# A change to a kernel

A Trainium2 kernel in Tile. Each change is traced through the code before it is run; then its result is given, and at the end why.

## The inputs

From the reference program:

~~~python
D_MODEL = 1024
BATCH = 1
SEQ = 128
DEPTH = 1
DEC_BATCH = 1
DEC_SEQ = 512
PAST_LEN = 128
GRID_W = 64
N_DIR = 2
D_LRU = 1024
LRU_HEADS = 16
LRU_BLOCK = D_LRU // LRU_HEADS
CONV_W = 4
LRU_C = 8.0
D_S5 = 512
S5_GROUP = 16
S5_GROUPS = D_S5 // S5_GROUP
S5_STATE = 64
D_FF = 2816
EPS = 1e-6
kernel_name = "hybrid_rglru_s5_diffusion_step"
~~~

The reference program's inputs, by name, type and shape:

~~~text
x_prompt: float32 [1, 128, 1024]
x_sample: float32 [1, 512, 1024]
c: float32 [1, 1024]
state_lru: float32 [1, 1, 2, 1024]
state_s5_re: float32 [1, 1, 2, 32, 64]
state_s5_im: float32 [1, 1, 2, 32, 64]
c_ctx: float32 [1024]
w_mod: float32 [1, 1024, 6144]
b_mod: float32 [1, 6144]
g_pre_mix: float32 [1, 1024]
g_post_mix: float32 [1, 1024]
g_pre_ffn: float32 [1, 1024]
g_post_ffn: float32 [1, 1024]
w_in: float32 [1, 1024, 2560]
conv_w: float32 [1, 4, 1024]
conv_b: float32 [1, 1024]
lru_w_r: float32 [1, 2, 16, 64, 64]
lru_b_r: float32 [1, 2, 1024]
lru_w_i: float32 [1, 2, 16, 64, 64]
lru_b_i: float32 [1, 2, 1024]
lru_lambda: float32 [1, 2, 1024]
s5_a_re: float32 [1, 2, 32, 64]
s5_a_im: float32 [1, 2, 32, 64]
s5_log_dt: float32 [1, 2, 32]
s5_b_re: float32 [1, 2, 32, 64, 16]
s5_b_im: float32 [1, 2, 32, 64, 16]
s5_c_re: float32 [1, 2, 32, 16, 64]
s5_c_im: float32 [1, 2, 32, 16, 64]
s5_d: float32 [1, 512]
s5_w_glu: float32 [1, 512, 512]
s5_b_glu: float32 [1, 512]
w_proj_lru: float32 [1, 1024, 1024]
w_proj_s5: float32 [1, 512, 1024]
w_gate: float32 [1, 1024, 2048]
b_gate: float32 [1, 2048]
w_out: float32 [1, 1024, 1024]
w_ff_in: float32 [1, 1024, 5632]
w_ff_out: float32 [1, 2816, 1024]
~~~

## The kernel

This version passes the check below. Parts that the changes do not touch are left out, as marked.

~~~python
import math
from contextlib import ExitStack
import concourse.bass as bass
import concourse.tile as tile
from concourse import mybir
from concourse.masks import make_identity
from concourse._compat import with_exitstack
F32 = mybir.dt.float32
F32R = mybir.dt.float32r
AF = mybir.ActivationFunctionType
ALU = mybir.AluOpType
PSUM = bass.MemoryType.PSUM
DRAM = bass.MemoryType.DRAM
D = 1024
KD = D // 128
NP = 128
NS = 512
T = NP + NS
HT = T // 2
TW = 648
TS = T + 2
GRID_W = 64
NCH = 81
D_S5 = 512
G5 = 32
N5 = 64
H5 = 16
DFF = 2816
KFF = DFF // 128
EPS = 1e-6
DBG = {}
@with_exitstack
def hybrid_step_kernel(ctx: ExitStack, tc: tile.TileContext, A, y_prompt, y_sample, o_lru, o_re, o_im):
    nc = tc.nc
    PE, ACT, DVE, POOL, SP = nc.tensor, nc.scalar, nc.vector, nc.gpsimd, nc.sync
    ctx.enter_context(tc.manual_schedule())
    cp = ctx.enter_context(tc.tile_pool(name="const", bufs=1, side="left"))
# ... lines 38 to 44 stand in the diff
    def act(out, in_, func, **kw):
        ACT.activation(out=out, in_=in_, func=func, **kw)
    def mm(out, lhsT, rhs, start, stop):
        PE.matmul(out, lhsT=lhsT, rhs=rhs, start=start, stop=stop, skip_group_check=True)
    def psq(name):
        return ps.tile([128, 1024], F32, tag="q", name=name)
    def ttile(name, shape=(128, TW), dt=F32, pool=None):
        return (pool or tp).tile(list(shape), dt, tag="t", name=name)
    def dump(name, ap):
        if name in DBG:
            SP.dma_start(out=DBG[name], in_=ap)
    ident = cp.tile([128, 128], F32, name="ident")
    make_identity(nc, ident)
    halfpi = cp.tile([128, 1], F32, name="halfpi")
    POOL.memset(halfpi, math.pi / 2)
    def transpose(out, in_):
        k = in_.shape[0]
        PE.transpose(out, in_, ident[0:k, 0:k])
    def warm(func):
        act(cp.tile([128, 2], F32, tag="shift", bufs=2, name="warm")[:, 0:1], halfpi, func)
    def keep_busy(n):
        q = psq("busy")
        for _ in range(n):
            transpose(q[:, 0:128], ident)
    units = []
    state = {"fetched": 0, "split": 0, "cap": 2}
    def unit(src, shape, split=True):
        units.append({"src": src, "shape": list(shape), "split": split})
        return len(units) - 1
    def fetch_to(n):
        while state["fetched"] < min(n, state["cap"]):
            u = units[state["fetched"]]
            pool, tag, bufs = u.get("rawpool", (wp, "raw", 4))
            u["raw"] = pool.tile(u["shape"], F32, tag=tag, bufs=bufs, name="raw")
            SP.dma_start(out=u["raw"], in_=u["src"])
            state["fetched"] += 1
    def split_next(eng=None, lo_eng=None, late=None):
        while state["split"] < len(units):
            i = state["split"]
            u = units[i]
            state["split"] += 1
            if not u["split"]:
                continue
            fetch_to(i + 1)
            pool, bufs = u.get("pool", (wp, 3))
            u["hi"] = pool.tile(u["shape"], F32R, tag="wh", bufs=bufs, name="wh")
            u["lo"] = pool.tile(u["shape"], F32R, tag="wl", bufs=bufs, name="wl")
            if eng is None:
                act(u["hi"], u["raw"], AF.Copy)
            else:
                eng.tensor_copy(out=u["hi"], in_=u["raw"])
            if late is None:
                tt(u["lo"], u["raw"], u["hi"], ALU.subtract, lo_eng)
            else:
                late.append(lambda: tt(u["lo"], u["raw"], u["hi"], ALU.subtract))
            fetch_to(i + 5)
            return True
        return False
    def use(i, ahead=2, eng=None):
        while True:
            done = [j for j in range(state["split"], len(units)) if units[j]["split"]]
            nxt = done[0] if done else len(units)
            n_ahead = sum(units[j]["split"] for j in range(i + 1, nxt))
            if nxt > i and (n_ahead >= ahead or not done):
                break
            split_next(eng)
        return units[i]["hi"], units[i]["lo"]
    def split_act(hi, lo, src, hi_eng="act", lo_eng=None):
        if hi_eng == "act":
            act(hi, src, AF.Copy)
        else:
            hi_eng.tensor_copy(out=hi, in_=src)
        tt(lo, src, hi, ALU.subtract, lo_eng)
    def mtile(q, w, x, ks, first=True, last=True, halves=(0, 1), ht=HT):
        n = len(ks)
        for a, k in enumerate(ks):
            wh, wl = w[a]
            xh, xl = x[k]
            for b, (ww, xx) in enumerate(((wh, xh), (wh, xl), (wl, xh))):
                for h in halves:
                    e = xx.shape[-1] if h else ht
                    mm(q[:, 512 - ht + h * ht:512 - ht + e], ww, xx[:, h * ht:e],
                       first and a == 0 and b == 0, last and a == n - 1 and b == 2)
    def wblocks(i, n=KD, c0=0, ahead=2, eng=None):
        hi, lo = use(i, ahead, eng)
        return [(hi[:, k, c0:c0 + 128], lo[:, k, c0:c0 + 128]) for k in range(n)]
    def colmajor(w, c0, n=128):
        return w[:, c0:c0 + n].rearrange("(k p) c -> p k c", p=128)
    w_in, w_gate, w_mod = A["w_in"][0], A["w_gate"][0], A["w_mod"][0]
    w_plru, w_ps5, w_out = A["w_proj_lru"][0], A["w_proj_s5"][0], A["w_out"][0]
    w_ffi, w_ffo, w_glu = A["w_ff_in"][0], A["w_ff_out"][0], A["s5_w_glu"][0]
    U_XS = [unit(colmajor(w_in, 2048 + m * 128), (128, KD, 128)) for m in range(4)]
    U_G, U_MOD = [], {1: [], 2: []}
    def mod_units(g, k):
        for a in range(2):
            c0 = g * 2048 + a * 1024
            U_MOD[g].append(unit(w_mod[k * 128:(k + 1) * 128, c0:c0 + 1024], (128, 1024), split=False))
    GO = [m for m in range(16) if m != 7] + [7]
    for m in range(15):
        U_G.append(unit(colmajor(w_gate, GO[m] * 128), (128, KD, 128)))
        if 6 <= m < 14:
            mod_units(1, m - 6)
    U_XA, U_GA = [], []
    U_GLU = None
    for c in range(0, 8, 2):
        for j in range(2):
            U_XA.append(unit(colmajor(w_in, (c + j) * 128), (128, KD, 128)))
        for j in range(2):
            U_GA.append(unit(colmajor(w_in, 1024 + (c + j) * 128), (128, KD, 128)))
            if c + j == 0:
                U_GLU = [unit(w_glu[:, m * 256:m * 256 + 256].rearrange("(k p) c -> p k c", p=128), (128, 4, 256))
                         for m in range(2)]
    U_PS = [unit(w_ps5[:, m * 256:m * 256 + 256].rearrange("(k p) c -> p k c", p=128), (128, 4, 256))
            for m in range(2)]
    U_G.append(unit(colmajor(w_gate, GO[15] * 128), (128, KD, 128)))
    U_PS += [unit(w_ps5[:, m * 256:m * 256 + 256].rearrange("(k p) c -> p k c", p=128), (128, 4, 256))
             for m in range(2, 4)]
    U_PL, U_WO = [], []
    for m in range(16):
        if 2 <= m < 10:
            mod_units(2, m - 2)
        if m < 8:
            U_PL.append(unit(colmajor(w_plru, m * 128), (128, KD, 128)))
        else:
# ... lines 169 to 176 stand in the diff
    s5 = s5p.__enter__()
    stp = tc.tile_pool(name="start", bufs=1, side="right")
    st = stp.__enter__()
    crow = ttile("crow")[0:16, 0:128]
    SP.dma_start(out=crow[0:8], in_=A["c_ctx"].rearrange("(k p) -> k p", p=128))
    SP.dma_start(out=crow[8:16], in_=A["c"][0].rearrange("(k p) -> k p", p=128))
    lr = st.tile([64, N5], F32, name="lr")
    li = st.tile([64, N5], F32, name="li")
    ldt = st.tile([64, 1], F32, name="ldt")
    ACT.dma_start(out=ldt, in_=A["s5_log_dt"][0].rearrange("d (g o) -> (d g) o", o=1))
    ACT.dma_start(out=lr, in_=A["s5_a_re"][0].rearrange("d g p -> (d g) p"))
    ACT.dma_start(out=li, in_=A["s5_a_im"][0].rearrange("d g p -> (d g) p"))
    def htile(name, dt, n):
        return hp.tile([128, KD * TS], dt, tag="H", name=name)[:, 0:n]
    xall = htile("xall", F32, 5 * D).rearrange("p (i c) -> p i c", i=5)
    ball = htile("ball", F32, 5 * D)
    br = ball[0:64, 0:3072].rearrange("p (a b) -> p a b", a=3)
    B2 = ball[:, 3072:5120].rearrange("p (a b c) -> p a b c", a=2, c=H5)
    for i in range(5):
        SP.dma_start(out=xall[:, i], in_=A["x_prompt"][0] if i == 0 else A["x_sample"][0, (i - 1) * 128:i * 128, :])
    for i, nm in enumerate(("s5_b_re", "s5_b_im", "s5_b_re")):
        POOL.dma_start(out=br[:, i, :], in_=A[nm][0].rearrange("d g p h -> (d g) (p h)"))
    rows = ttile("rows")
    vrow, h0row, srow, brow = rows[:, 0:128], rows[0:64, 128:256], rows[0:16, 256:384], rows[0:56, 384:512]
    POOL.dma_start(out=brow[0:48], in_=A["b_mod"][0].rearrange("(k p) -> k p", p=128))
    POOL.dma_start(out=brow[48:56], in_=A["g_pre_mix"][0].rearrange("(k p) -> k p", p=128))
    VOFF = {}
    off = 0
    DVE.memset(vrow, 0.0)
    for name, n in (("g_pre_ffn", 8), ("conv_w", 32), ("conv_b", 8), ("s5_d", 4),
                    ("s5_b_glu", 4), ("b_gate", 16), ("lru_b_r", 16), ("lru_b_i", 16), ("lru_lambda", 16)):
        src = A[name][0]
        if len(src.shape) == 2:
            src = src.rearrange("a (k p) -> (a k) p", p=128)
        else:
            src = src.rearrange("(k p) -> k p", p=128)
        POOL.dma_start(out=vrow[off:off + n], in_=src)
        VOFF[name] = off
        off += n
    POOL.dma_start(out=srow, in_=A["state_lru"][0, 0].rearrange("d (k p) -> (d k) p", p=128))
    POOL.dma_start(out=h0row[0:32], in_=A["state_s5_re"][0, 0].rearrange("d (g a) p -> (d g) (a p)", a=2))
    POOL.dma_start(out=h0row[32:64], in_=A["state_s5_im"][0, 0].rearrange("d (g a) p -> (d g) (a p)", a=2))
    wm = {}
    def wm_load(a, k, tag):
        t = wp.tile([128, 1024], F32, tag=tag, bufs=4 if tag == "raw" else 3, name="wm")
        SP.dma_start(out=t, in_=w_mod[k * 128:(k + 1) * 128, a * 1024:(a + 1) * 1024])
        wm[a, k] = t
    for k, tag in enumerate(("raw", "raw", "wh", "wl", "wh", "wl", "wh", "wl")):
        wm_load(1, k, tag)
    fetch_to(2)
# ... lines 227 to 230 left out
    DVE.scalar_tensor_tensor(out=ct_, in0=ct_, scalar=1.0, in1=crow, op0=ALU.add, op1=ALU.mult)
    q = psq("q_c")
    transpose(q[:, 0:16], ct_)
    DVE.tensor_scalar(out=cst[:, :, 0:2], in0=q[:, 0:16].rearrange("p (s k) -> p k s", s=2), scalar1=0.5,
                      scalar2=None, op0=ALU.mult)
    brv = br.rearrange("r c (p h) -> r h c p", h=H5)
    qb = []
    for i in range(2):
        q = psq("q_b")
        for h in range(H5):
            transpose(q[:, h * 64:(h + 1) * 64], brv[:, h, i:i + 2, :])
        qb.append(q)
# ... lines 243 to 248 left out
    DVE.tensor_scalar(out=R(R_LRD), in0=lr, scalar1=dt, scalar2=None, op0=ALU.mult)
    DVE.tensor_scalar(out=R(R_LID), in0=li, scalar1=dt, scalar2=None, op0=ALU.mult)
    act(R(R_MAG), R(R_LRD), AF.Exp)
    MAGIC = 12582912.0
    DVE.tensor_scalar(out=R(R_N), in0=R(R_LID), scalar1=1.0 / (2 * math.pi), scalar2=MAGIC,
                      op0=ALU.mult, op1=ALU.add)
    DVE.tensor_scalar(out=R(R_N), in0=R(R_N), scalar1=-MAGIC, scalar2=None, op0=ALU.add)
    prev = R(R_LID)
    for cw in (6.28125, 1.9350051879882812e-3, 3.0199159819567e-7):
        DVE.scalar_tensor_tensor(out=R(R_RED), in0=R(R_N), scalar=-cw, in1=prev, op0=ALU.mult, op1=ALU.add)
        prev = R(R_RED)
    PIF = 3.1415925
    DVE.tensor_scalar(out=R(R_RED), in0=R(R_RED), scalar1=PIF, scalar2=-PIF, op0=ALU.min, op1=ALU.max)
# ... lines 262 to 264 left out
    DVE.tensor_copy(out=B2[:, 0].rearrange("p g h -> p h g"), in_=qb[0].rearrange("p (h g) -> p h g", g=64))
# ... lines 266 to 268 left out
    tt(R(R_DEN), R(R_DEN), R(R_U), ALU.add)
    DVE.reciprocal(out=R(R_DEN), in_=R(R_DEN))
    tt(R(R_ARE), R(R_MAG), R(R_COS), ALU.mult)
    tt(R(R_AIM), R(R_MAG), R(R_SIN), ALU.mult)
    DVE.tensor_scalar(out=R(R_N), in0=R(R_ARE), scalar1=-1.0, scalar2=None, op0=ALU.add)
    tt(R(R_T), R(R_N), lr, ALU.mult)
    tt(R(R_U), R(R_AIM), li, ALU.mult)
    tt(R(R_T), R(R_T), R(R_U), ALU.add)
# ... lines 277 to 279 left out
    tt(R(R_T), R(R_T), R(R_U), ALU.subtract)
    tt(R(R_COS), R(R_T), R(R_DEN), ALU.mult)
    for i, src in enumerate((R_ARE, R_AIM, R_MAG, R_COS)):
        DVE.tensor_copy(out=dup[:, i], in_=R(src).unsqueeze(1).to_broadcast([64, 2, N5]))
    keep_busy(1)
    q = psq("q_a")
# ... lines 286 to 289 left out
    for i0, i1 in ((0, 3), (3, 5)):
        for i in range(i0, i1):
            junk = psq("junk")
            act(junk, xall[:, i], AF.Square, accum_out=ss[:, i:i + 1])
        o = ss[:, i0:i1]
        DVE.tensor_scalar(out=o, in0=o, scalar1=1.0 / D, scalar2=EPS, op0=ALU.mult, op1=ALU.add)
        DVE.reciprocal(out=o, in_=o)
# ... lines 297 to 300 left out
    act(bev[1], qb[1].rearrange("p (h g) -> p h g", g=64), AF.Copy)
# ... lines 302 to 307 left out
        DVE.tensor_copy(out=dst[:, 0:64], in_=q[:, i * 64:(i + 1) * 64])
# ... lines 309 to 313 left out
    DVE.tensor_scalar(out=FIS[0:64], in0=FST[0:64, 1, 0:64], scalar1=-1.0, scalar2=None, op0=ALU.mult)
    DVE.tensor_copy(out=FIS[64:128], in_=FST[64:128, 1, 0:64])
    AX = s5.tile([128, 2, 2, 32], F32, name="AX")
    def signed_pair(dst, src):
        DVE.tensor_scalar(out=dst[:, 0, :], in0=src, scalar1=-1.0, scalar2=None, op0=ALU.mult)
        DVE.tensor_copy(out=dst[:, 1, :], in_=src)
# ... lines 320 to 323 left out
    POOL.memset(BB[:, 64], 0.0)
# ... lines 325 to 329 left out
    DVE.tensor_copy(out=bn[0:64, 0], in_=B2v[0:64, 0, :, 0, :])
    DVE.tensor_copy(out=bn[64:128, 0], in_=B2v[64:128, 1, :, 1, :])
    DVE.tensor_copy(out=bn[0:64, 1], in_=B2v[0:64, 1, :, 0, :])
    DVE.tensor_copy(out=bn[64:128, 1], in_=B2v[64:128, 0, :, 1, :])
    def dsl(d):
        return slice(16 * d, 16 * d + 16)
    def cmul(dst, src, re, imx):
        for d in range(2):
            s = dsl(d)
            tt(gtmp[:, 0], src[d], re[:, s].unsqueeze(1).unsqueeze(3).to_broadcast([128, 2, 16, H5]),
               ALU.mult, POOL)
            tt(gtmp[:, 1], src[d][:, ::-1],
               imx[:, :, s].unsqueeze(3).to_broadcast([128, 2, 16, H5]), ALU.mult, POOL)
            tt(dst[d], gtmp[:, 0], gtmp[:, 1], ALU.add, POOL)
    def gslot(k):
        return [Gt[:, :, dsl(0), 7 - k, :], Gt[:, :, dsl(1), k, :]]
    tt(BB[:, 0:64], B2[:, 0], FST[:, 0, 0:64].unsqueeze(2).to_broadcast([128, 64, H5]), ALU.mult, POOL)
    tt(btmp, B2[:, 1], FIS.unsqueeze(2).to_broadcast([128, 64, H5]), ALU.mult, POOL)
    tt(BB[:, 0:64], BB[:, 0:64], btmp, ALU.add, POOL)
# ... lines 349 to 360 left out
    def mod0_step(a, k, q):
        for j in range(4):
            mm(q[32 * j:32 * j + 32, 0:256], cst[:, k, :], wm[a, k][:, j * 256:(j + 1) * 256],
               k == 0, k == KD - 1)
    def mod0_done(a, q):
        row = ttile("mrow")[:, 0:256]
        act(row, q[:, 0:256], AF.Copy)
# ... lines 368 to 370 left out
        tt(mod0[:, a].rearrange("p (j b) s -> p b j s", b=2),
           q2[:, 0:256].rearrange("p (b j s) -> p b j s", b=2, j=4)[:, :, :, 0:2],
           bmt[:, a * 8:a * 8 + 8].rearrange("p (j b) -> p b j", b=2).unsqueeze(3).to_broadcast([128, 2, 4, 2]),
           ALU.add)
    gsc = dp.tile([2, 2, 1024], F32, name="gsc")
    mq = {}
    def mod_step(g, k, w):
        if k == 0:
            mq[g] = psq("q_m")
        for j in range(4):
            mm(mq[g][32 * j:32 * j + 32, 0:512], cst[:, k, :],
               w[j // 2][:, (j % 2) * 512:(j % 2) * 512 + 512], k == 0, k == KD - 1)
    def mod_pre(g):
# ... lines 384 to 387 left out
        for s in range(2):
            r = 32 * j0 + s
            o = g * 2048 + j0 * 512
            SP.dma_start(out=bm[r:r + 33:32], in_=A["b_mod"][0, o:o + 1024].rearrange("(j c) -> j c", j=2))
            SP.dma_start(out=gx[r:r + 33:32], in_=A[nm][0].rearrange("(j c) -> j c", j=2))
        return bm, gx
    def mod_done(g, pre=None):
        q = mq[g]
        row = ttile("mrow")[:, 0:512]
        act(row, q[:, 0:512], AF.Copy)
        q2 = psq("q_m2")
        for b in range(4):
            transpose(q2[:, b * 128:(b + 1) * 128], row[:, b * 128:(b + 1) * 128])
        tt(modT[:, g], q2[:, 0:512].rearrange("p (b j s) -> p b j s", b=4, j=4)[:, :, :, 0:2],
           bmt[:, g * 16:(g + 1) * 16].rearrange("p (j b) -> p b j", b=4).unsqueeze(3).to_broadcast([128, 4, 4, 2]),
           ALU.add)
        if g:
            bm, gx = pre
            tt(bm, row, bm, ALU.add)
            tt(gx, bm, gx, ALU.mult)
            for j in range(2):
                r = 32 * ((g - 1) * 2 + j)
                SP.dma_start(out=gsc[g - 1, :, j * 512:(j + 1) * 512], in_=gx[r:r + 2])
    def mod_raw(g, k):
        fetch_to(U_MOD[g][2 * k + 1] + 1)
        return [units[U_MOD[g][2 * k + a]]["raw"] for a in range(2)]
    q = psq("q_v")
    transpose(q[:, 0:56], brow)
    DVE.tensor_copy(out=bmt, in_=q[:, 0:56])
    xnT = []
    qm = psq("q_m")
    for k in range(KD):
        q = psq("q_x")
# ... lines 421 to 423 left out
        if k % 2:
            DVE.tensor_copy(out=t[:, 0:T], in_=q[:, 0:T])
        else:
            act(t[:, 0:T], q[:, 0:T], AF.Copy)
        xnT.append(t)
        mod0_step(1, k, qm)
    late = []
    split_next(late=late)
# ... lines 432 to 434 left out
    def mod_vecs(i):
        gsh, hsh, gsc_, hsc, gn = 1, 1, 2, 0, "g_pre_ffn"
        for jj in range(2):
            DVE.tensor_copy(out=sh[:, i, 4 * jj:4 * jj + 4], in_=modT[:, gsh, :, hsh * 2 + jj, :])
            DVE.scalar_tensor_tensor(
                out=sc[:, i, 4 * jj:4 * jj + 4], in0=modT[:, gsc_, :, hsc * 2 + jj, :], scalar=1.0,
                in1=V[:, VOFF[gn] + 4 * jj:VOFF[gn] + 4 * jj + 4].unsqueeze(2).to_broadcast([128, 4, 2]),
                op0=ALU.add, op1=ALU.mult)
    DVE.scalar_tensor_tensor(
        out=sc[:, 0], in0=mod0[:, 1], scalar=1.0,
        in1=bmt[:, 48:56].unsqueeze(2).to_broadcast([128, KD, 2]),
        op0=ALU.add, op1=ALU.mult)
    late[0]()
    hnh = htile("hnh", F32R, KD * TS).rearrange("p (k t) -> p k t", k=KD)
    hnl = htile("hnl", F32R, KD * TS).rearrange("p (k t) -> p k t", k=KD)
    def hn_make(k):
        t = xnT[k]
        seg = ((0, NP), (NP, T))
        for s, (a, b) in enumerate(seg):
            act(hnh[:, k, a:b], t[:, a:b], AF.Copy, scale=sc[:, 0, k, s:s + 1])
        for s, (a, b) in enumerate(seg):
            DVE.scalar_tensor_tensor(out=hnl[:, k, a:b], in0=t[:, a:b], scalar=sc[:, 0, k, s:s + 1],
                                     in1=hnh[:, k, a:b], op0=ALU.mult, op1=ALU.subtract)
    hn_make(0)
    split_next()
    for k in range(1, KD):
        hn_make(k)
    for k, tag in enumerate(("raw", "raw", "wh", "wl", "raw", "raw", "raw", "raw")):
        wm_load(0, k, tag)
    state["cap"] = len(units)
    hn = [(hnh[:, k], hnl[:, k]) for k in range(KD)]
    q = psq("q_v")
# ... lines 467 to 469 left out
    DVE.tensor_copy(out=V, in_=q[:, 0:128])
    DVE.tensor_copy(out=h0, in_=q[:, 128:144])
    DVE.tensor_copy(out=s0, in_=q[:, 512:576].rearrange("p (a b) -> p a b", a=2))
    sp = cp.tile([128, 2, 16], F32, name="sp")
    lam = V[:, VOFF["lru_lambda"]:VOFF["lru_lambda"] + 16]
    def softplus():
# ... lines 476 to 478 left out
        DVE.tensor_scalar(out=w16[:, 1], in0=w16[:, 0], scalar1=2.0, scalar2=None, op0=ALU.add)
        DVE.reciprocal(out=w16[:, 1], in_=w16[:, 1])
# ... lines 481 to 483 left out
        for n in (15, 13, 11, 9, 7, 5, 3, 1):
            tt(w16[:, 3], w16[:, 3], w16[:, 2], ALU.mult)
            DVE.tensor_scalar(out=w16[:, 3], in0=w16[:, 3], scalar1=1.0 / n, scalar2=None, op0=ALU.add)
        tt(w16[:, 3], w16[:, 3], w16[:, 1], ALU.mult)
        DVE.tensor_scalar(out=w16[:, 4], in0=lam, scalar1=-1.0, scalar2=0.0, op0=ALU.mult, op1=ALU.max)
        DVE.scalar_tensor_tensor(out=w16[:, 5], in0=w16[:, 3], scalar=2.0, in1=w16[:, 4],
                                 op0=ALU.mult, op1=ALU.add)
        DVE.tensor_scalar(out=sp[:, 0], in0=w16[:, 5], scalar1=4.0, scalar2=None, op0=ALU.mult)
        DVE.tensor_scalar(out=sp[:, 1], in0=w16[:, 5], scalar1=-8.0, scalar2=None, op0=ALU.mult)
# ... lines 493 to 495 left out
    def c_tables():
        for i, dst in enumerate((P0, Q0)):
            q = psq("q_cc")
# ... lines 499 to 501 left out
            if i == 0:
                act(dv[0:64], q[0:64], AF.Copy)
                act(dv[64:128], q[64:128], AF.Copy, scale=-1.0)
            else:
                act(dv, q, AF.Copy)
# ... lines 507 to 510 left out
    def shift(q, bias=None, eng=None):
        b = cp.tile([128, 2], F32, tag="shift", bufs=2, name="shift")
        if eng is DVE:
            DVE.tensor_copy(out=b, in_=q[:, 832:834])
        elif bias is None:
            act(b, q[:, 832:834], AF.Copy)
# ... lines 517 to 519 left out
    def seg_act(out, q, func, b):
        for s, (lo_, hi_) in enumerate(((0, NP), (NP, T))):
            act(out[:, lo_:hi_], q[:, 192 + lo_:192 + hi_], func, bias=b[:, s:s + 1])
    def xs_out(m, q):
# ... lines 524 to 528 left out
        DVE.tensor_scalar(out=v[:, :, 17:81], in0=q[:, 320:832].rearrange("p (j c) -> p j c", j=8),
                          scalar1=b[:, 1:2], scalar2=None, op0=ALU.add)
        SP.dma_start(out=Ud[8 * m:8 * m + 8].rearrange("g h j c -> (g h) (j c)"), in_=xu)
        for j in range(8):
            SP.dma_start(out=U[m][16 * j:16 * j + 16].rearrange("h (g c) -> h g c", c=NCH),
                         in_=Ud[8 * m:8 * m + 8, :, j, :].rearrange("g h c -> h g c"))
    keep_busy(10)
    xq = [psq(f"q_xs{m}") for m in range(3)]
    qm = psq("q_m")
    mod0_step(0, 0, qm)
    for k in range(KD):
        for m in range(2):
            w = [(units[U_XS[m]]["hi"][:, k], units[U_XS[m]]["lo"][:, k])]
            mtile(xq[m], w, hn, [k], first=k == 0, last=k == KD - 1, halves=(0,))
            if m == 0 and k < KD - 1:
                mod0_step(0, k + 1, qm)
        if k == 4:
            w2 = wblocks(U_XS[2], ahead=0)
    mod0_done(0, qm)
    for i, nm in enumerate(("s5_c_re", "s5_c_im", "s5_c_re")):
        SP.dma_start(out=cr[:, :, i, :], in_=A[nm][0].rearrange("d (o g) h p -> (g h) (d o) p", g=8))
    shv = mod0[:, 0]
    DVE.tensor_copy(out=hnh[:, :, T:TS], in_=shv)
# ... lines 552 to 580 left out
    fp = tc.tile_pool(name="scan", bufs=1, side="right")
    fpool = fp.__enter__()
# ... lines 583 to 592 left out
    def state_stage(d):
# ... lines 594 to 609 left out
        for lo_, n in ((0, 6), (6, 6), (12, 4)):
# ... lines 611 to 620 left out
            src = q.rearrange("p (r c) -> p r c", r=2)[:, :, 0:n * NCH].rearrange("p r (g c) -> p r g c", c=NCH)
# ... lines 622 to 636 left out
        DVE.tensor_copy(out=F[:, :, :, 17], in_=s0)
# ... lines 638 to 686 left out
        SP.dma_start(out=Kd[4 * qi:4 * qi + 4].rearrange("g p x -> (g p) x"), in_=kt)
    def y_load(ct, half):
        tk = ttile("tk")
# ... lines 690 to 714 left out
        for _ in range(7):
# ... lines 716 to 748 left out
    def y_mm(ct, tks, Hst):
        ysb = [ttile(f"ysb{a}") for a in range(2)]
        for half in range(2):
            tk = tks[half]
# ... lines 753 to 761 left out
            for a in range(2):
                src = q[0:NCH, 0:512].rearrange("p (g j h) -> p j g h", g=4, j=8)[:, ::-1][:, 4 * a:4 * a + 4]
# ... lines 764 to 766 left out
                else:
                    DVE.tensor_copy(out=dst, in_=src)
        return ysb
    def y_out(ct, ysb):
        q = psq("q_yt")
# ... lines 772 to 777 left out
        act(v[:, NP:T].rearrange("p (a j c) -> p a j c", a=2, j=4), qv[:, :, :, 17:81], AF.Gelu_apprx_tanh)
        vs.append(v)
    lw = []
    def lw_fetch(c):
        for i, nm in enumerate(("lru_w_r", "lru_w_i")):
            for a in range(2):
                SP.dma_start(
# ... lines 785 to 790 left out
    def lru_xa(c):
        q = psq("q_xa")
        mtile(q, wblocks(U_XA[c]), hn, range(KD))
        return q
    lps = [tp]
    def lru_x(c, q):
        x = ttile("xap", pool=lps[-1])
        POOL.memset(x[:, 0:2], 0.0)
        POOL.memset(x[:, 130:133], 0.0)
        POOL.memset(x[:, 645:648], 0.0)
        b = shift(q, eng=DVE)
        DVE.tensor_scalar(out=x[:, 2:130], in0=q[:, 192:320], scalar1=b[:, 0:1], scalar2=None, op0=ALU.add)
        DVE.tensor_scalar(out=x[:, 133:645], in0=q[:, 320:832], scalar1=b[:, 1:2], scalar2=None, op0=ALU.add)
        return x
    def lru_conv(c, x):
        u = ttile("u")[:, 0:644]
        cw = lambda k: vec("conv_w", k * 8 + c)
        DVE.tensor_scalar(out=u, in0=x[:, 0:644], scalar1=cw(0), scalar2=vec("conv_b", c),
                          op0=ALU.mult, op1=ALU.add)
        for k in range(1, 4):
            DVE.scalar_tensor_tensor(out=u, in0=x[:, k:k + 644], scalar=cw(k), in1=u, op0=ALU.mult, op1=ALU.add)
        uh = ttile("uh", dt=F32R)[:, 0:644]
        ul = ttile("ul", dt=F32R)[:, 0:644]
        DVE.tensor_copy(out=uh, in_=u)
        fr[c] = (u, uh, ul)
    def lru_ul(c):
        u, uh, ul = fr[c][0:3]
        tt(ul, u, uh, ALU.subtract, POOL)
    def lru_w(c):
        wh = ttile("lwh", dt=F32R, pool=lp)[:, 0:512].rearrange("p (a c) -> p a c", a=4)
        wl = ttile("lwl", dt=F32R, pool=lp)[:, 0:512].rearrange("p (a c) -> p a c", a=4)
        act(wh, lw[c % 2], AF.Copy)
        tt(wl, lw[c % 2], wh, ALU.subtract)
        fr[c] += (wh, wl)
        if c + 2 < 8:
            lw_fetch(c + 2)
    def lru_ga(c, ahead=2):
        q = psq("q_ga")
        mtile(q, wblocks(U_GA[c], ahead=ahead), hn, range(KD))
        return q
    def lru_gelu(c, q):
        g = ttile("gel")[:, 0:T]
# ... lines 833 to 835 left out
    def lru_gates(c):
        u, uh, ul, wh, wl = fr.pop(c)
        r = {}
        for d, i in DI:
            q = psq("q_gl")
            a = 2 * d + i
            for b, (ww, xx) in enumerate(((wh, uh), (wl, uh), (wh, ul))):
                for h in range(2):
                    mm(q[:, 190 + 322 * h:190 + 322 * (h + 1)], ww[:, a], xx[:, 322 * h:322 * (h + 1)],
# ... lines 845 to 848 left out
            if i:
                tt(t, t, u, ALU.mult, POOL)
# ... lines 851 to 869 left out
    def lru_drive(ta, cs, eng=None):
        for c in cs:
            for d in range(2):
                t = ta[c, d]
                DVE.scalar_tensor_tensor(out=t, in0=bk[c][d, 0], scalar=1.0, in1=t, op0=ALU.add, op1=ALU.mult)
                tt(bk[c][d, 1], bk[c][d, 1], t, ALU.mult, eng or POOL)
    def lru_scan(c, eng=None):
        r = bk.pop(c)
        h = [ttile("hh", pool=lp) for d in range(2)]
        for d in range(2):
            for p0, n, o in SEG:
# ... lines 881 to 884 left out
                DVE.tensor_tensor_scan(out=ov, data0=av, data1=bv, initial=ini, op0=ALU.mult, op1=ALU.add)
        (eng or POOL).tensor_copy(out=nl[:, 0, c:c + 1], in_=h[0][:, NP - 1:NP])
        (eng or POOL).tensor_copy(out=nl[:, 1, c:c + 1], in_=h[1][:, 0:1])
        hf, hb = h[0][:, 0:T], h[1][:, 0:T]
        tt(hf, hf, hb, ALU.add, eng or POOL)
        bk[c] = hf
    def lru_finish(c, eng=None):
        hf = bk.pop(c)
        tt(hf, hf, gel.pop(c), ALU.mult)
        yh = ttile(f"yah{c}", dt=F32R, pool=lp)[:, 0:T]
        yl = ttile(f"yal{c}", dt=F32R, pool=lp)[:, 0:T]
        DVE.tensor_copy(out=yh, in_=hf)
        tt(yl, hf, yh, ALU.subtract, eng)
        ya.append((yh, yl))
        dump(f"ya{c}", hf)
    fin = ttile("fin")
    DVE.tensor_copy(out=fin[:, 0:64].rearrange("p (a b) -> p a b", a=2), in_=F[:, :, :, 16])
    hst = y_states(0)
    gate_job(13)
    q = psq("q_ns")
    transpose(q[0:64, 0:128], fin[:, 0:64])
    fo = ttile("fin")
    DVE.tensor_copy(out=fo[0:64, 0:128], in_=q[0:64, 0:128])
    SP.dma_start(out=o_re[0, 0].rearrange("d (g a) p -> (d g) (a p)", a=2), in_=fo[0:32, 0:128])
    SP.dma_start(out=o_im[0, 0].rearrange("d (g a) p -> (d g) (a p)", a=2), in_=fo[32:64, 0:128])
    xs0 = []
    for ct in range(4):
# ... lines 912 to 922 left out
        if ct in (1, 2):
            xs0.append(lru_x(ct - 1, xq))
    lru_gelu(0, gq)
    fp.__exit__(None, None, None)
    s5p.__exit__(None, None, None)
    lpool = tc.tile_pool(name="lru", bufs=27, side="right")
    lp = lpool.__enter__()
    lps.append(lp)
    for i in range(2):
        lw.append(lp.tile([128, 4, 128], F32, tag=f"lw{i}", bufs=1, name=f"lw{i}"))
        DVE.memset(lw[i], 0.0)
        lw_fetch(i)
    for ct in range(4):
        v = vs[ct]
        vh = ttile(f"vsh{ct}", dt=F32R, pool=lp)[:, 0:T]
        vl = ttile(f"vsl{ct}", dt=F32R, pool=lp)[:, 0:T]
        DVE.tensor_copy(out=vh, in_=v[:, 0:T])
        tt(vl, v[:, 0:T], vh, ALU.subtract)
        vsh.append((vh, vl))
    yf, ys = [], []
    def glu_job(m):
        q = psq("q_glu")
        mtile(q, wblocks(U_GLU[m // 2], 4, (m % 2) * 128), vsh, range(4))
        g = ttile("sg")[:, 0:T]
        act(g, q[:, 192:832], AF.Sigmoid, bias=vec("s5_b_glu", m))
        tt(g, g, vs[m][:, 0:T], ALU.mult)
        yf.append(g)
        dump(f"ys{m}", g)
# ... lines 951 to 959 left out
    for c in range(2, 8, 2):
# ... lines 961 to 964 left out
        xq.append(lru_xa(c + 1))
# ... lines 966 to 975 left out
        gq = [lru_ga(c), lru_ga(c + 1, ahead=1)]
        ta = lru_decay((c - 2, c - 1))
        lru_drive(ta, (c - 2, c - 1))
        if c == 6:
            use(U_PS[0], 0)
            for m, g in enumerate(yf):
                yh = ttile(f"ysh{m}", dt=F32R)[:, 0:T]
                yl = ttile(f"ysl{m}", dt=F32R)[:, 0:T]
                DVE.tensor_copy(out=yh, in_=g)
                tt(yl, g, yh, ALU.subtract)
                ys.append((yh, yl))
# ... lines 987 to 991 left out
    def gate_load(m, pool):
        g = ttile("gld", pool=pool)[:, 0:T]
# ... lines 994 to 996 left out
    def ps5_job(m):
        q = psq("q_p5")
        mtile(q, wblocks(U_PS[m // 2], 4, (m % 2) * 128), ys, range(4))
        t = gate_t.pop(8 + m)
        tt(t, q[:, 192:832], t, ALU.mult)
        mp.append(t)
# ... lines 1003 to 1009 left out
    split_next()
    for m in range(8, 15):
        gate_load(m, tp)
    ta = lru_decay((6, 7), split_next, lambda: split_next(lo_eng=POOL))
# ... lines 1014 to 1021 left out
    split_next(lo_eng=POOL)
    ps5(2)
    lru_scan(6, DVE)
    gate_load(15, tp)
# ... lines 1026 to 1028 left out
    lru_finish(6, POOL)
# ... lines 1030 to 1037 left out
    def mix_split(m):
        if m == 7:
            tt(mp[m], t, mp[m], ALU.add, POOL)
            dump(f"m{m}", mp[m])
        mh = ttile(f"mh{m}", dt=F32R)[:, 0:T]
        ml = ttile(f"ml{m}", dt=F32R)[:, 0:T]
        act(mh, mp[m], AF.Copy)
        tt(ml, mp[m], mh, ALU.subtract)
        mt.append((mh, ml))
    for m in range(8):
        mod_step(2, m, mod_raw(2, m))
        q = psq("q_pl")
        mtile(q, wblocks(U_PL[m]), ya, range(KD))
# ... lines 1051 to 1055 left out
        t = g if m < 7 else ttile("t7")[:, 0:T]
        tt(t, q[:, 192:832], g, ALU.mult)
        if m < 7:
            tt(mp[m], t, mp[m], ALU.add, POOL)
            dump(f"m{m}", mp[m])
        if m == 1:
            q = psq("q_nl")
# ... lines 1063 to 1065 left out
            SP.dma_start(out=o_lru[0, 0].rearrange("d (k p) -> (d k) p", p=128), in_=nlo[0:16, 0:128])
        if m == 3:
            pre2 = mod_pre(2)
    fetch_to(state["split"] + 4)
    lpool.__exit__(None, None, None)
    wop = tc.tile_pool(name="wo", bufs=5, side="right")
    wo = wop.__enter__()
    for k in range(3, 8):
        units[U_WO[k]]["pool"] = (wo, 5)
    for k in range(6, 8):
        units[U_WO[k]]["rawpool"] = (wo, "x1", 2)
    G1 = [wo.tile([128, D], F32, tag=f"G1{s}", bufs=1, name=f"G1{s}") for s in range(2)]
    x1d = dp.tile([5, 128, D], F32, name="x1d")
    hn2h = htile("hn2h", F32R, KD * T).rearrange("p (k t) -> p k t", k=KD)
    hn2l = htile("hn2l", F32R, KD * T).rearrange("p (k t) -> p k t", k=KD)
    st2 = cp.tile([128, 5, 4], F32, name="st2")
    xr = {}
    def x_load(i):
        t = wo.tile([128, D], F32, tag="xr", bufs=2, name="xr")
        src = A["x_prompt"][0] if i == 0 else A["x_sample"][0, (i - 1) * 128:i * 128, :]
        SP.dma_start(out=t, in_=src)
        xr[i] = t
    def rstd(o, eng_sum):
        DVE.tensor_scalar(out=o, in0=eng_sum, scalar1=1.0 / D, scalar2=EPS, op0=ALU.mult, op1=ALU.add)
        DVE.reciprocal(out=o, in_=o)
        act(o, o, AF.Sqrt)
    xn2 = {}
    def wo_mm(i, mid):
        q = psq("q_wo")
        tok = slice(128 * i, 128 * i + 128)
        for k in range(KD):
# ... lines 1097 to 1100 left out
            wh, wl = use(U_WO[k], 0)
            mh, ml = mt[k]
            for b, (xx, ww) in enumerate(((mh, wh), (ml, wh), (mh, wl))):
                for h in range(2):
                    mm(q[:, h * 512:(h + 1) * 512], xx[:, tok], ww[:, h * 512:(h + 1) * 512],
                       k == 0 and b == 0, k == KD - 1 and b == 2)
        return q
    def wo_evac(i, q):
        s = min(i, 1)
        x1 = wo.tile([128, D], F32, tag="x1", bufs=2, name="x1")
        act(x1, q, AF.Square, accum_out=st2[:, i, 0:1])
        rstd(st2[:, i, 1:2], st2[:, i, 0:1])
        DVE.scalar_tensor_tensor(out=x1, in0=q, scalar=st2[:, i, 1:2], in1=G1[s], op0=ALU.mult, op1=ALU.mult)
        tt(x1, x1, xr.pop(i), ALU.add)
        SP.dma_start(out=x1d[i], in_=x1)
        dump(f"x1_{i}", x1)
        w = wo.tile([128, D], F32, tag="xw", bufs=2, name="xw")
        act(w, x1, AF.Square, accum_out=st2[:, i, 2:3])
        rstd(st2[:, i, 3:4], st2[:, i, 2:3])
        DVE.tensor_scalar(out=w, in0=x1, scalar1=st2[:, i, 3:4], scalar2=None, op0=ALU.mult)
        xn2[i] = w
    def hn2_tile(i):
        s = min(i, 1)
        tok = slice(128 * i, 128 * i + 128)
        w = xn2.pop(i)
        q = psq("q_x2")
        for k in range(KD):
            transpose(q[:, k * 128:(k + 1) * 128], w[:, k * 128:(k + 1) * 128])
        w3 = w.rearrange("p (k t) -> p k t", k=KD)
        for k in range(KD):
            DVE.tensor_scalar(out=w3[:, k], in0=q[:, k * 128:(k + 1) * 128], scalar1=sc[:, 1, k, s:s + 1],
                              scalar2=sh[:, 1, k, s:s + 1], op0=ALU.mult, op1=ALU.add)
        for a in range(2):
            ks = slice(4 * a, 4 * a + 4)
            act(hn2h[:, ks, tok], w3[:, ks], AF.Copy)
            tt(hn2l[:, ks, tok], w3[:, ks], hn2h[:, ks, tok], ALU.subtract)
    for i in range(5):
        mid = {7: lambda: hn2_tile(i - 1)} if i else {3: lambda: mix_split(7)}
        if i == 4:
            mid[3] = lambda: [split_next(lo_eng=(DVE, POOL, POOL)[j]) for j in range(3)]
        q = wo_mm(i, mid)
        if i == 0:
            for s in range(2):
                SP.dma_start(out=G1[s], in_=gsc[0, s:s + 1, :].to_broadcast([128, D]))
            x_load(0)
            x_load(1)
        elif i < 4:
            x_load(i + 1)
        if i == 0:
            warm(AF.Sqrt)
            mod_done(2, pre2)
            mod_vecs(1)
        wo_evac(i, q)
    hn2 = [(hn2h[:, k], hn2l[:, k]) for k in range(KD)]
    acts = []
    ffq = {}
    def ff_mm(j, halves=(0, 1)):
        m, i = divmod(j, 2)
        if j not in ffq:
            ffq[j] = psq("q_ff")
        w = wblocks(U_FI[m][i], ahead=2 if len(halves) == 2 else 0)
        cut = 2 if j == 2 and halves == (0,) else KD
        mtile(ffq[j], w, hn2, range(cut), True, cut == KD, halves, 384 if j < 3 else HT)
        if cut < KD:
            hn2_tile(4)
            mtile(ffq[j], w[cut:], hn2, range(cut, KD), False, True, halves, 384)
    def ff_act(m):
        s = ttile("sl")[:, 0:T]
# ... lines 1169 to 1192 stand in the diff
    f0 = [fg[:, 2 * D + i * 512:2 * D + (i + 1) * 512] for i in range(5)]
    for s in range(2):
        SP.dma_start(out=G2[s], in_=gsc[1, s:s + 1, :].to_broadcast([128, D]))
    for i in range(5):
        SP.dma_start(out=x1b[:, i], in_=x1d[i])
    st3 = cp.tile([128, 5, 4], F32, name="st3")
    def ff_block(h, blk, i, acc, w):
        wh, wl = w
        tok = slice(128 * i, 128 * i + 128)
        for kk in range(2):
            k = 2 * blk + kk
            ah, al = acts[k]
# ... lines 1205 to 1218 stand in the diff
        act(junk, acc0[i], AF.Square, accum_out=st3[:, i, 0:1])
# ... lines 1220 to 1227 stand in the diff
        w = use(U_FO[1][blk])
        for i in (0, 1, 4, 2, 3):
            ff_block(1, blk, i, acc1[i], w)
    ws = [use(U_FO[1][blk], 0) for blk in range(NB - LAST, NB)]
    for i in (0, 4, 2, 1, 3):
        for j, blk in enumerate(range(NB - LAST, NB)):
            ff_block(1, blk, i, acc1[i], ws[j])
        s = min(i, 1)
        junk = ttile("junk")[:, 0:512]
        act(junk, acc1[i], AF.Square, accum_out=st3[:, i, 1:2])
        tt(st3[:, i, 2:3], st3[:, i, 0:1], st3[:, i, 1:2], ALU.add)
        rstd(st3[:, i, 3:4], st3[:, i, 2:3])
        r = st3[:, i, 3:4]
        o0, o1 = x1b[:, i, 0:512], x1b[:, i, 512:1024]
        t = ttile("fo")[:, 0:512]
        DVE.scalar_tensor_tensor(out=t, in0=acc1[i], scalar=r, in1=G2[s][:, 512:1024], op0=ALU.mult, op1=ALU.mult)
        dst = y_prompt[0] if i == 0 else y_sample[0, (i - 1) * 128:i * 128, :]
        if i == 3:
            DVE.scalar_tensor_tensor(out=o0, in0=f0[i], scalar=r, in1=o0, op0=ALU.mult, op1=ALU.add)
            SP.dma_start(out=dst[:, 0:512], in_=o0)
            tt(o1, t, o1, ALU.add)
            ACT.dma_start(out=dst[:, 512:1024], in_=o1)
        else:
# ... lines 1251 to 1257 stand in the diff
        's5_c_im', 's5_d', 's5_w_glu', 's5_b_glu', 'w_proj_lru', 'w_proj_s5', 'w_gate', 'b_gate', 'w_out',
        'w_ff_in', 'w_ff_out']
_OUTS = [(1, 128, 1024), (1, 512, 1024), (1, 1, 2, 1024), (1, 1, 2, 32, 64), (1, 1, 2, 32, 64)]
def kernel(**inputs):
    import numpy as np
    import concourse.bacc as bacc
    from concourse.bass_utils import run_bass_kernel_spmd
    nc = bacc.Bacc("TRN2", target_bir_lowering=False, num_devices=1)
    arrays, aps = {}, {}
    for name in _INS:
        a = np.ascontiguousarray(inputs[name])
        arrays[f"in_{name}"] = a
        aps[name] = nc.dram_tensor(f"in_{name}", a.shape, mybir.dt.from_np(a.dtype), kind="ExternalInput").ap()
    outs = [nc.dram_tensor(f"out_{i}", list(s), F32, kind="ExternalOutput").ap() for i, s in enumerate(_OUTS)]
    with tile.TileContext(nc) as tc:
        hybrid_step_kernel(tc, aps, *outs)
    r = run_bass_kernel_spmd(nc, [arrays], core_ids=[0])
    return tuple(r.results[0][f"out_{i}"] for i in range(len(_OUTS)))
~~~

## The check

Each version is built for the chip and then run in the instruction-level simulator with its race detector on. The run must end, and the outputs must be finite and agree with the reference within bounds. A version can fail by a data race, a semaphore race, a deadlock, NaN or inf, wrong values, a read of memory that it has not written, or a refusal by the build. The simulator fills memory that was never written with NaN and refuses most reads of bytes that still belong to an earlier tile. Tile gives a tile its slot at its first write; tiles of one tag take their slots in the order in which the code first writes them, while other ready work may be reordered; a deadlock over slots is found when the kernel is built.

## Change 1, to the kernel above

~~~diff
--- before.py
+++ after.py
@@ -38,7 +38,8 @@
     wp = ctx.enter_context(tc.tile_pool(name="weights", bufs=3, side="left"))
     hp = ctx.enter_context(tc.tile_pool(name="hn", bufs=2, side="left"))
     tp = ctx.enter_context(tc.tile_pool(name="tok", bufs=20, side="left"))
-    ps = ctx.enter_context(tc.tile_pool(name="ps", bufs=4, space=PSUM))
+    psm = tc.tile_pool(name="ps", bufs=4, space=PSUM)
+    ps = psm.__enter__()
     dp = ctx.enter_context(tc.tile_pool(name="dram", bufs=1, space=DRAM))
     def tt(out, a, b, op, eng=None):
         (eng or DVE).tensor_tensor(out=out, in0=a, in1=b, op=op)
@@ -169,8 +170,7 @@
             U_WO.append(unit(w_out[(m - 8) * 128:(m - 7) * 128, :], (128, 1024)))
     U_FI = []
     for m in range(KFF):
-        U_FI.append((unit(colmajor(w_ffi, m * 128), (128, KD, 128)),
-                     unit(colmajor(w_ffi, DFF + m * 128), (128, KD, 128))))
+        U_FI.append([unit(colmajor(w_ffi, c), (128, KD, 128), split=m < 2) for c in (m * 128, DFF + m * 128)])
     U_FO = [[unit(w_ffo[b * 256:(b + 1) * 256, h * 512:(h + 1) * 512].rearrange("(k p) c -> p k c", p=128),
                   (128, 2, 512)) for b in range(KFF // 2)] for h in range(2)]
     s5p = tc.tile_pool(name="s5", bufs=1, side="right")
@@ -1169,24 +1169,141 @@
         a, b = [ffq.pop(j)[:, 128:768] if j < 3 else ffq.pop(j)[:, 192:832] for j in (2 * m, 2 * m + 1)]
         act(s, a, AF.Silu)
         tt(s, s, b, ALU.mult)
-        pool = tp if m < 8 else fpool
-        ah = ttile(f"ah{m}", dt=F32R, pool=pool)[:, 0:T]
-        al = ttile(f"al{m}", dt=F32R, pool=pool)[:, 0:T]
-        act(ah, s, AF.Copy)
-        tt(al, s, ah, ALU.subtract)
-        acts.append((ah, al))
+        acts.append(s)
         dump(f"act{m}", s)
     for j in range(3):
         ff_mm(j, (0,))
     wop.__exit__(None, None, None)
-    fpl = tc.tile_pool(name="ff", bufs=28, side="right")
+    NTP, NAH = 17, 3
+    fpl = tc.tile_pool(name="ff", bufs=KFF - NTP + NAH, side="right")
     fpool = fpl.__enter__()
-    for j in range(2 * KFF):
-        ff_mm(j, (1,) if j < 3 else (0, 1))
-        if j < 3:
-            split_next()
-        if j % 2:
-            ff_act(j // 2)
+    bpl = tc.tile_pool(name="sums", bufs=1, side="right")
+    bp = bpl.__enter__()
+    ff_mm(0, (1,))
+    split_next()
+    ff_mm(1, (1,))
+    KH = KD // 2
+    lo_t, hi_t = slice(0, HT), slice(HT, T)
+    Th = bp.tile([128, 3, KH, HT], F32R, name="Th")
+    Tl = bp.tile([128, 3, KH, HT], F32R, name="Tl")
+    f = [ttile(f"f{k}") for k in range(KD)]
+    for k in range(KH):
+        for kk, eng in ((k, POOL), (k + KH, DVE)):
+            tt(f[kk][:, 0:T], hn2h[:, kk], hn2l[:, kk], ALU.add, eng)
+    ff_act(0)
+    tab = []
+    for k in range(KH):
+        a, b = [ttile(f"tk{j}")[:, 0:T].rearrange("p (j t) -> p j t", j=2) for j in range(2)]
+        p, q = f[k], f[k + KH]
+        tt(a[:, 0], p[:, hi_t], p[:, lo_t], ALU.subtract)
+        tt(a[:, 1], q[:, hi_t], a[:, 0], ALU.subtract)
+        act(Th[:, 0:2, k], a, AF.Copy)
+        tt(b[:, 0], q[:, hi_t], p[:, hi_t], ALU.subtract, POOL)
+        tt(b[:, 1], q[:, lo_t], a[:, 1], ALU.subtract, POOL)
+        tt(Tl[:, 0:2, k], a, Th[:, 0:2, k], ALU.subtract)
+        tab.append(b)
+    ff_mm(2, (1,))
+    def t3_split():
+        for k in range(KH):
+            act(Th[:, 2, k], tab[k][:, 0], AF.Copy)
+            tt(Tl[:, 2, k], tab[k][:, 0], Th[:, 2, k], ALU.subtract)
+    def t4_split():
+        for k in range(KH):
+            act(hn2h[:, k, hi_t], tab[k][:, 1], AF.Copy)
+            tt(hn2l[:, k, hi_t], tab[k][:, 1], hn2h[:, k, hi_t], ALU.subtract)
+    def raws(m):
+        fetch_to(U_FI[m][1] + 1)
+        return [units[u]["raw"] for u in U_FI[m]]
+    def sums(m):
+        ra, rb = raws(m)
+        s12 = bp.tile([128, 2, KH, 128], F32, tag="s12", bufs=1, name="s12")
+        s34 = bp.tile([128, 2, KH, 128], F32, tag="s34", bufs=1, name="s34")
+        tt(s12[:, 0], rb[:, 0:KH], rb[:, KH:KD], ALU.add, POOL)
+        tt(s12[:, 1], s12[:, 0], ra[:, 0:KH], ALU.subtract, POOL)
+        tt(s34[:, 0], ra[:, 0:KH], rb[:, 0:KH], ALU.subtract, POOL)
+        tt(s34[:, 1], ra[:, KH:KD], s12[:, 1], ALU.subtract, POOL)
+        return ra, s12, s34, rb[:, KH:KD]
+    def wsplit(src, small=False):
+        hi, lo = [bp.tile([128, KH, 128], F32R, tag=t, bufs=2, name=t) if small
+                  else wp.tile([128, KD, 128], F32R, tag=t, name=t) for t in (("qh", "ql") if small else ("wh", "wl"))]
+        src = src if small or len(src.shape) == 3 else src.rearrange("p a k c -> p (a k) c")
+        act(hi, src, AF.Copy)
+        tt(lo, src, hi, ALU.subtract)
+        return [(hi[:, k:k + KH], lo[:, k:k + KH]) for k in range(0, KH if small else KD, KH)]
+    def prod(o, w, x, first=True):
+        for k in range(KH):
+            for b, (ww, xx) in enumerate(((w[0], x[0]), (w[0], x[1]), (w[1], x[0]))):
+                mm(o[:, 0:HT], ww[:, k], xx[:, k], first and k == 0 and b == 0, k == KH - 1 and b == 2)
+    pre = {}
+    ff_mm(3)
+    sm = sums(2)
+    x1 = wsplit(sm[0])
+    x2 = wsplit(sm[1])
+    ff_act(1)
+    t3_split()
+    x3 = wsplit(sm[2])
+    x4 = wsplit(sm[3], True)
+    psm.__exit__(None, None, None)
+    psm = tc.tile_pool(name="banks", bufs=8, space=PSUM)
+    pb = psm.__enter__()
+    def bank(name):
+        return pb.tile([128, 512], F32, tag="b", name=name)
+    B11, B21, B22 = [[h[:, k0:k0 + KH, t] for h in (hn2h, hn2l)] for k0, t in ((0, lo_t), (KH, lo_t), (KH, hi_t))]
+    T1, T2, T3 = [(Th[:, j], Tl[:, j]) for j in range(3)]
+    T4 = [h[:, 0:KH, hi_t] for h in (hn2h, hn2l)]
+    SPLIT_AHEAD = []
+    for m in range(2, KFF):
+        more = m + 1 < KFF
+        X, Y, Z = [bank(f"ff{n}") for n in "XYZ"]
+        m1, m5, u2, u3 = [bp.tile([128, HT], F32, tag=n, name=n) for n in ("m1", "m5", "u2", "u3")]
+        s = ttile(f"act{m}", pool=tp if m < NTP else fpool)[:, 0:T]
+        prod(X, x1[0], B11)
+        act(m1, X[:, 0:HT], AF.Copy)
+        if m == 2:
+            t4_split()
+        if more:
+            sm = sums(m + 1)
+        prod(Y, x2[0], T1)
+        act(m5, Y[:, 0:HT], AF.Copy)
+        prod(X, x2[1], T2, False)
+        act(u2, X[:, 0:HT], AF.Copy)
+        prod(Z, x1[1], B21)
+        tt(s[:, lo_t], Z[:, 0:HT], m1, ALU.add)
+        if more:
+            y1 = wsplit(sm[0])
+        prod(X, x3[0], T3, False)
+        act(u3, X[:, 0:HT], AF.Copy)
+        if more:
+            y2 = wsplit(sm[1])
+        prod(Y, x3[1], B22, False)
+        tt(s[:, hi_t], Y[:, 0:HT], u2, ALU.add)
+        tt(u3, u3, m5, ALU.add, POOL)
+        act(s, s, AF.Silu)
+        if more:
+            y3 = wsplit(sm[2])
+        prod(X, x4[0], T4, False)
+        tt(s[:, hi_t], s[:, hi_t], u3, ALU.mult)
+        tt(s[:, lo_t], s[:, lo_t], X[:, 0:HT], ALU.mult)
+        if more:
+            y4 = wsplit(sm[3], True)
+            if m + 2 < KFF:
+                raws(m + 2)
+            x1, x2, x3, x4 = y1, y2, y3, y4
+        acts.append(s)
+        dump(f"act{m}", s)
+    ah = {}
+    def act_split(m, pool):
+        s = acts[m]
+        hi = ttile(f"ah{m}", dt=F32R, pool=pool)[:, 0:T]
+        lo = s.bitcast(F32R)
+        act(hi, s, AF.Copy)
+        tt(lo, s, hi, ALU.subtract)
+        acts[m] = (hi, lo)
+    for m in range(NAH):
+        act_split(m, fpool)
+    bpl.__exit__(None, None, None)
+    opl = tc.tile_pool(name="ffo", bufs=KFF - NAH, side="right")
+    opool = opl.__enter__()
     x1b = htile("x1b", F32, 5 * D).rearrange("p (i c) -> p i c", i=5)
     fg = htile("fg", F32, 5 * D)
     G2 = [fg[:, s * D:(s + 1) * D] for s in range(2)]
@@ -1205,14 +1322,15 @@
             for b, (xx, ww) in enumerate(((ah, wh), (al, wh), (ah, wl))):
                 mm(acc, xx[:, tok], ww[:, kk], k == 0 and b == 0, k == KFF - 1 and b == 2)
     NB = KFF // 2
-    qa = [psq("q_f0") for _ in range(3)]
-    acc0 = [qa[i // 2][:, (i % 2) * 512:(i % 2 + 1) * 512] for i in range(5)]
+    acc0 = [bank("f0") for _ in range(5)]
     for blk in range(NB):
         w = use(U_FO[0][blk])
+        for m in range(2 * blk, min(2 * blk + 4, KFF)):
+            if not isinstance(acts[m], tuple):
+                act_split(m, opool)
         for i in range(5):
             ff_block(0, blk, i, acc0[i], w)
-    qb = [psq("q_f1") for _ in range(1)]
-    acc1 = {0: qb[0][:, 0:512], 1: qb[0][:, 512:1024], 4: qa[2][:, 512:1024]}
+    acc1 = {i: bank("f1") for i in (0, 1, 4)}
     def f_half(i):
         s = min(i, 1)
         junk = ttile("junk")[:, 0:512]
@@ -1220,8 +1338,8 @@
         tt(f0[i], acc0[i], G2[s][:, 0:512], ALU.mult)
     for i in range(4):
         f_half(i)
-    qc = psq("q_f2")
-    acc1[2], acc1[3] = qc[:, 0:512], qc[:, 512:1024]
+    for i in (2, 3):
+        acc1[i] = bank("f1")
     f_half(4)
     LAST = 3
     for blk in range(NB - LAST):
@@ -1251,7 +1369,9 @@
             DVE.scalar_tensor_tensor(out=o0, in0=f0[i], scalar=r, in1=o0, op0=ALU.mult, op1=ALU.add)
             tt(o1, t, o1, ALU.add, POOL)
             SP.dma_start(out=dst, in_=x1b[:, i])
+    opl.__exit__(None, None, None)
     fpl.__exit__(None, None, None)
+    psm.__exit__(None, None, None)
 _INS = ['x_prompt', 'x_sample', 'c', 'state_lru', 'state_s5_re', 'state_s5_im', 'c_ctx', 'w_mod', 'b_mod',
         'g_pre_mix', 'g_post_mix', 'g_pre_ffn', 'g_post_ffn', 'w_in', 'conv_w', 'conv_b', 'lru_w_r', 'lru_b_r',
         'lru_w_i', 'lru_b_i', 'lru_lambda', 's5_a_re', 's5_a_im', 's5_log_dt', 's5_b_re', 's5_b_im', 's5_c_re',
~~~

### Trace

1. The hunks in order.
 - PSUM pool `ps` (4 tiles of 2 banks) becomes a hand-closed `psm`.
 - `U_FI` becomes lists; units with m >= 2 get `split=False`.
 - `ff_act` keeps only `s` (tag "t" of `tp`). Pool "ff" shrinks to 8 slots and a new right-side pool "sums" appears.
 - Tables `Th`, `Tl` are built from `hn2h`/`hn2l`. Functions `raws`, `sums`, `wsplit`, `prod` are added. `t4_split` overwrites part of `hn2h`/`hn2l`.
 - A seven-product loop runs for m = 2..21 on one-bank PSUM tiles (8 of tag "b").
 - `act_split` writes `lo` over `s`; pool "ffo" has 19 slots.
 - The second feed-forward product uses `bank` tiles. The exits are rearranged.

2. Does the seven-product algebra hold? Let A11, A12 be the halves of `ra`, and A21, A22 those of `rb`. `sums` gives S1=A21+A22, S2=S1-A11, S3=A11-A21, S4=A12-S2. The tables give T1=B12-B11, T2=B22-T1, T3=B22-B12, T4=B21-T2. X runs P1, +S2T2 (`u2`), +S3T3 (`u3`), +A22T4, which is C21. Z+`m1` is C11. Y = S1T1+S4B22, and with `u2` it is C12. `u3+m5` is C22. T4 has its sign reversed, and the code adds its product. The values are right.

3. PSUM flags: `prod(..., False)` resumes X after ACT has read it. X, Y and Z are separate whole banks, so no other group's first matmul clears X's bits. The Trainium skill's PSUM page says a matmul without `first_mm` adds where the bit is set, and that a synchronised mid-group read is allowed. Each output is 320 fp32 columns, inside a 512-column bank. This closes.

4. Space on the right, bytes per partition.
 - "sums": `Th`+`Tl` 2*15360=30720, `s12`+`s34` 8192, `qh`/`ql` 8192, four of 1280=5120; total 52224.
 - "ff": 8*2592=20736. Together 72960.
 - The earlier "lru" pool takes 27*2592+2*2048=74080 and "wo" 73728, against the same left-side pools. The peak does not grow.
 - "ff"+"ffo" = 27*2592=69984.

5. Slots of the long-lived tiles. In `tp` the acts m=0..16 take 17 of 20, leaving 3 for `junk` and `fo`. Pool "ff" gets acts 17..21 plus three `ah`, which is 8. Pool "ffo" gets m=3..21, which is 19. During table building: 8 `f`, one `s`, at most four `b` and a rolling `a`, under 20. These counts agree.

6. `act_split`: ACT reads `s` into `hi`, then DVE writes `lo` over `s` at the same addresses and the same 4-byte width. The data dependency through that tile orders the two, and `hi` is separate. `t4_split` writes `hn2h[:, 0:4, 320:640]` after `ff_mm(3)` and the table reads in program order; that is a tracked write after read.

7. Now the unit queue, the place where `split=False` changes behaviour. Do the calls of `use` and `split_next` still stop where the raw tiles need them to stop? In the `wo` loop at i=4, `mid[3]` calls `split_next` three times: FI[0][0], FI[0][1], FI[1][0]. The calls `ff_mm(0..2, (0,))` pass one half, so `ahead` is 0 and nothing more is split.
 After `ff_mm(0, (1,))`, `split_next()` splits FI[1][1] and `fetch_to(i + 5)` fetches four raws beyond it: FI[2][0], FI[2][1], FI[3][0], FI[3][1]. Tag "raw" has 4 buffers, so this fits once FI[1][1]'s own raw has been read.

8. Next `ff_mm(3)`. Its halves are the default `(0, 1)`, so `ahead=2 if len(halves) == 2 else 0` gives 2. In `use(U_FI[1][1], 2)`, `state["split"]` is FI[1][1]+1. `done` lists only units with the split flag, so its first is FO[0][0], 40 units further on. `n_ahead = sum(units[j]["split"] for j in range(i + 1, nxt))` adds 40 False values and gives 0. The break needs `n_ahead >= ahead` or `not done`; 0 >= 2 is false and `done` holds 22 units. So `split_next` is called.

9. Inside it, `if not u["split"]: continue` passes the 40 units, and then `fetch_to(i + 1)` runs for i = FO[0][0]. `state["cap"]` was set to `len(units)`, so it gives no stop. The loop issues raw DMAs for FI[4][0] through FI[21][1], 36 tiles, and then FO[0][0], all of tag "raw" in 4 slots. None of FI[2], FI[3] or later has been read at this point in the code. `U_FI[m]` has no "rawpool", so the slots are those of `wp`.

10. Can those DMAs drain? The DMA of FI[4][0] needs the slot of FI[2][0]. That slot is released after its readers: `sums(2)` on POOL and `x1 = wsplit(sm[0])`, whose `act(hi, src, AF.Copy)` reads `ra` whole on ACT and whose subtract reads it on DVE. Both stand after `ff_mm(3)`. The `wsplit` tile `hi` has tag "wh" of `wp`. FO[0][0]'s `u["hi"]` has the same tag and is written earlier in the code, so it must be first written before it.

11. The cycle: `hi` of FO[0][0] waits for its raw. That raw is the 37th new tile of tag "raw" and follows FI[4][0]. FI[4][0] waits for release of FI[2][0]. That release waits for `wsplit(sm[0])`, whose "wh" tile waits its turn behind FO[0][0]'s "wh". Could reordering of ready work break it? POOL may run `sums(2)` early, but the ACT read of `ra` writes a "wh" tile, and the order within that tag is fixed. Every edge is a slot or data edge, so no schedule satisfies them. In issue order it also closes: `tc.manual_schedule()` makes ScalarE issue its instructions in the order written, and FO[0][0]'s copy stands ahead of the `wsplit` copy.

12. Does the later `raws` repair the order? `fetch_to(U_FI[m][1] + 1)` finds `fetched` already past it and does nothing. The queue stays as step 9 left it.

13. Weighing: algebra, PSUM flags, space and slot counts close. The unit queue in `ff_mm(3)` asks for two units ahead and leaps over 40 unread raws into a 4-slot tag, with the release behind the waiter. This is certain on every schedule, and slot deadlocks are found at the build, before any value is computed. The forecast is a deadlock over the "raw" and "wh" slots.

Verdict before the run: it deadlocks (chance of passing: 4 in 100).

### Result

The version deadlocked.

~~~text
DeadlockException: Deadlock detected!
Tile raw_6426 (needed by I-6427, InstDMACopy from kernel.py::80) is waiting for a slot of tag 'raw' (without tag= or offset=, a tile's tag is its name) of pool 'weights' (bufs=4); all of that tag's slots are held by raw_6112, raw_6118, raw_6124, raw_6322.
Tile s12_6632 (needed by I-6634, InstTensorTensor from kernel.py::45) is waiting for a slot of tag 's12' (without tag= or offset=, a tile's tag is its name) of pool 'sums' (bufs=1); all of that tag's slots are held by s12_6566.
If the tiles on a line above must be live at the same time, raise bufs= for their tag or give some of them another tag.
  line 1392, in kernel: with tile.TileContext(nc) as tc:
~~~

## Trying a fix

Steps 8 to 11 found this: raw_6426 is the raw of FI[4][0], and raw_6112, raw_6118, raw_6124, raw_6322 are those of FI[2] and FI[3]. s12_6632, held up by s12_6566, is the knock-on in sums(3). The repair must make ff_mm(3) ask for nothing ahead.

~~~diff
--- before.py
+++ after.py
@@ -1159,5 +1159,5 @@
         if j not in ffq:
             ffq[j] = psq("q_ff")
-        w = wblocks(U_FI[m][i], ahead=2 if len(halves) == 2 else 0)
+        w = wblocks(U_FI[m][i], ahead=0)
         cut = 2 if j == 2 and halves == (0,) else KD
         mtile(ffq[j], w, hn2, range(cut), True, cut == KD, halves, 384 if j < 3 else HT)
~~~

FI[1][1] is already split, so use returns at once and the queue stays at FI[3][1]. Each raws(m + 2) then follows the reads of FI[m], and FO[0][0] is reached only after the loop. The "wh" slots rotate with three live and "s12" is read before its successor. Remaining risks are the bitcast in act_split, the resumed PSUM groups and faults the build stop concealed; none shows in the counts. Chance of passing: 84 in 100.

The patched version was refused by the build.

~~~text
DOES NOT COMPILE: [INTERNAL_ERROR] [NCC_INLA001] Unhandled exception with message: === BIR verification failed ===
Reason: Instruction output is consumed by FP32r matmult I-9107 but is not rounded to FP32r
Instruction: I-6367
Opcode: Activation
Instruction Source: (Activation: I-6367)Source Kernel "kernel:"File "kernel.py",line 47
Output index: 0
Argument AP:
Access Pattern: [[648,128],[1,640]]
Offset: 0
Memory Location: {sl_6366}@SB<0,133248>(128x2592)#Internal DebugInfo: <sl_6366||[128, 648]>
[cut]
~~~

### A second try, on top of the first

The slot deadlock is gone; a fault that it hid now shows. The message, cut after its first frames, says that Activation I-6367 writes sl_6366 without rounding to FP32r, while matmult I-9107 consumes that tile as FP32r. The "sl" tile comes from ff_act: act(s, a, AF.Silu) writes it as F32. Change 1 then made act_split use lo = s.bitcast(F32R) and hand that view to ff_block. The later subtract into it does not satisfy the verifier, which charges the F32 writer of the same tile. The loop's act{m} tiles have the same slip. The repair must supply each lo as its own F32R tile, as ff_act once did with al. Making s F32R instead would round the value before the split and lose the low part.

~~~diff
--- before.py
+++ after.py
@@ -1296,5 +1296,5 @@
         s = acts[m]
         hi = ttile(f"ah{m}", dt=F32R, pool=pool)[:, 0:T]
-        lo = s.bitcast(F32R)
+        lo = ttile(f"al{m}", dt=F32R, pool=tp if m <= NTP else fpool)[:, 0:T]
         act(hi, s, AF.Copy)
         tt(lo, s, hi, ALU.subtract)
~~~

Every lo is now written only as F32R. In tp, 17 acts leave three slots: each lo takes one and its s gives one back. The lo of m=17 also goes to tp, leaving two for junk and fo, and frees the "ff" slot that m=18 takes, and so on to 21. "ff" stays within 8 slots, "ffo" at 19, and space does not grow. Values and races remain untested, so some risk stays. Chance of passing: 85 in 100.

The patched version passed the check.

The run confirms the whole patched version in the simulator; it was not run on a chip. For the check the patch cures both faults: the first edit removes the impossible order, the second removes the tile written as F32 and consumed as F32R. It gives up the look-ahead in `ff_mm` and the in-place `lo`; the seven products stay. No run tests the second edit alone. `split_next` can still fetch past unsplit units if a later edit calls it early.

## Why change 1 failed

The deciding rule is the check's own: tiles of one tag are first written in code order. A fetch placed ahead of the reads that free its slots is not fatal by itself, but here the read that frees FI[2][0] writes a "wh" tile whose turn comes after FO[0][0]'s, and FO[0][0]'s waits for a raw behind that fetch. Reordering cannot break that circle. Before the change the same `ahead=2` was harmless, because every FI unit was split and the next two satisfied it.

The second rule comes from the build's message: the output of an instruction such as this Activation, when an FP32r matmul consumes it, must be rounded to FP32r, and the refusal named an earlier plain F32 writer of the tile, although `lo` overwrote it through a bitcast. Before the change `al` was an F32R tile of its own.

On a chip. The build stops while the instructions are being ordered, so no program exists and nothing reaches a chip.

The trace in hindsight. The verdict was right, and steps 8, 9 and 11 decided it.

Step 7 is false in "`fetch_to(i + 5)` fetches four raws beyond it". That call fetches one, FI[3][1]. The three `mid[3]` splits had fetched FI[2][0], FI[2][1] and FI[3][0], which fits ids 6112, 6118, 6124 six apart and 6322 much later. The four held raws are still those named.

Step 10 is too narrow in "The DMA of FI[4][0] needs the slot of FI[2][0]": the message lists all four slots, and any of them would serve. FI[2][1] is copied by `wsplit(sm[3], True)` into tag "qh", which the "wh" order does not hold. In the code that copy stands on ACT behind FO[0][0]'s copy. Even with that one slot free, FI[4][1] would find none, since FI[2][0] waits on "wh" and FI[3] on `sums(3)`.

Step 6 has the order of `act_split` right, but it stopped at "the same 4-byte width". It did not ask whether a tile first written as F32 may feed an FP32r matmul, and the first patched build refused exactly that. Step 13's list of what closes leaves the same question out.

The result settles which tag blocks, "raw". The second blocked tag, "s12", was not foretold; it is a consequence. The message does not print the "wh" link, so that edge rests on the code and the tag-order rule.

To carry over. When a change exempts units from a shared look-ahead queue, recount every `ahead` request whose look-ahead can reach the exempt units: skipped units count as zero, and the fetch can run past unread tiles into a tag with few slots. When it reuses a tile through a bitcast, check the dtype of every writer of that tile too.
